# Three-kind gated attention layer with split-precision projections, norms and residual

A Trainium2 kernel in raw Bass, and a series of changes to it. Each change is traced through the code, then its result is given.

The kernel normalises 1,056 tokens, projects them tile by tile, runs sixteen attention units of three kinds, gates the result, and applies an output projection with a post norm and a residual. Every fp32 operand of a projection is split into a high and a low float32r part, and three products are summed in PSUM. Weight pieces pass through a ring of four slots: the sync queue loads `w_raw`, the scalar queue makes `w_hi`, the vector queue makes `w_lo`, and the tensor queue multiplies; `raw_in`, `hi_made`, `lo_made` and `piece_used` order the ring. Gated rows leave `gT` for the DRAM scratch `mixed_d` and come back into `act_lo`, where they are split again for `out_mm`. The output stage runs eight chunks, four column pieces for each of two token groups, with sixteen weight pieces per chunk.

## The inputs

The reference program's inputs, by name, type and shape:

~~~text
x_prompt: float32 [1, 1024, 2048]
x_sample: float32 [1, 32, 2048]
cache_a_k: float32 [1, 1, 512, 12, 64]
cache_a_v: float32 [1, 1, 512, 12, 64]
cache_b_k: float32 [1, 1, 128, 4, 64]
cache_b_v: float32 [1, 1, 128, 4, 64]
cache_c_k: float32 [1, 1, 512, 8, 64]
cache_c_v: float32 [1, 1, 512, 8, 64]
norm_pre: float32 [1, 2048]
norm_post: float32 [1, 2048]
w_in: float32 [1, 2048, 7168]
w_out: float32 [1, 2048, 2048]
attn_sinks: float32 [1, 12]
rel_bias: float32 [1, 8, 257]
~~~

## The kernel

This version passes the check below. Parts that the changes do not touch are left out, as marked.

~~~python
from contextlib import ExitStack
import concourse.bass as bass
import numpy as np
from concourse import mybir
F32, F32R, BF16 = mybir.dt.float32, mybir.dt.float32r, mybir.dt.bfloat16
ALU, ACT, AX = mybir.AluOpType, mybir.ActivationFunctionType, mybir.AxisListType
P = 128
D = 2048
KT = D // P
SEQ, DEC, PAST = 1024, 32, 512
TOK = SEQ + DEC
GROUPS = 3
GN = TOK // GROUPS
DH = 64
CHUNK = 64
H_A, H_B, H_BKV, H_C = 12, 12, 4, 8
W_A, W_B, KV_B, W_C = H_A * DH, H_B * DH, H_BKV * DH, H_C * DH
NA, NB, NC = H_A // 2, H_BKV // 2, H_C // 2
REP = H_B // H_BKV
WINDOW, CLIP = 128, 128
EPS = 1e-6
SCALE = DH ** -0.5
NEG = -1e30
E_CAP = 2.0 ** 60
A_Q, A_K, A_V, A_G = 0, W_A, 2 * W_A, 3 * W_A
B_Q = 4 * W_A
B_K, B_V, B_G = B_Q + W_B, B_Q + W_B + KV_B, B_Q + W_B + 2 * KV_B
C_Q = B_G + W_B
C_K, C_V, C_G = C_Q + W_C, C_Q + 2 * W_C, C_Q + 3 * W_C
PIECE = 512
RING = 4
TT = SEQ // P
UNITS = [("a", i, 0) for i in range(NA)] + [("c", c, 0) for c in range(NC)] + [("b", b, r) for b in range(NB) for r in range(REP)]
NU = len(UNITS)
KV = [{"a": i, "c": NA + i, "b": NA + NC + i}[kind] for kind, i, _ in UNITS]
NEW_KV = [u == 0 or KV[u] != KV[u - 1] for u in range(NU)]
SIDE = [(REP * i + r) % 2 for _, i, r in UNITS]
# ... lines 38 to 47 left out
TILE, FIRST = tile_table()
TILES = len(TILE)
TILE_OF = {t: n for n, t in enumerate(TILE)}
HALVED = [what in "qg" and UNITS[u][0] == "b" for what, u in TILE]
RAW = [16 * sum(1 + HALVED[t] for t in range(T + 1)) for T in range(TILES)]
TICKS = 12 * (TILES - 1)
SLOT = [12 * (FIRST[u] - 1) for u in range(NU)]
SLOT_LEN = [b - a for a, b in zip(SLOT, SLOT[1:] + [TICKS + 1])]
STORED = [16 * sum(1 + (UNITS[v][0] == "b") for v in range(u + 1)) for u in range(NU)]
A_STEPS = [s for m in range(4, TT) for s in ((m, PAST, P * (m - 3)), (m, 0, PAST))]
A_STEPS += [(m, 0, P * (m + 1)) for m in range(4)] + [(TT, 0, PAST + DEC)]
STEPS = {"a": len(A_STEPS), "c": TT + 1, "b": TT + 1}
STEP0 = [sum(STEPS[UNITS[v][0]] for v in range(u)) for u in range(NU + 1)]
HEADS = 2 * (TT + 1)
PV_OF = {"a": len(A_STEPS), "c": TT + 1, "b": TT + 1}
# ... lines 63 to 66 left out
A_GROUP_END, BAND_GROUP_END = (7, 11, 12), (3, 7, 8)
def step_starts(u):
    kind, i, r = UNITS[u]
    n = STEPS[kind]
    begin, end = {"a": (0, 48), "c": (5 if i == 0 else 2, 47)}.get(kind, (0, SLOT_LEN[u]))
    if (kind, i, r) == ("b", 0, 0):
        begin = 6
    return [SLOT[u] + begin + (end - begin) * x // n + 0.5 for x in range(n)]
START = [step_starts(u) for u in range(NU)]
def next_start(u, i):
    if i < len(START[u]):
        return START[u][i]
    if UNITS[u][0] == "b" and u + 1 < NU:
        return START[u + 1][i - len(START[u])]
    return START[u][-1] + 1.4 * (i + 1 - len(START[u]))
def turn_at(u, i):
    kind = UNITS[u][0]
    if kind != "b":
        return START[u][i] + {"a": 5, "c": 3}[kind]
    return next_start(u, i + 1) + 0.01
# ... lines 87 to 97 left out
def group_end_at(u, k):
    return values_at(u, (A_GROUP_END if UNITS[u][0] == "a" else BAND_GROUP_END)[k])
def unit_end_at(u):
    return group_end_at(u, 2)
ALL_STARTS = [s for u in range(NU) for s in START[u]]
def before_next_step(at):
    earlier, later = [s for s in ALL_STARTS if s < at + 1.2], [s for s in ALL_STARTS if s >= at + 1.2]
    if earlier:
        at = max(at, earlier[-1] + 4.0)
    return later[0] - 1.2 if later and later[0] < at + 6 else at
TURNS = {}
# ... lines 109 to 115 left out
USES = sorted([(START[u][i], (u, i)) for u in range(NU) for i in range(STEPS[UNITS[u][0]])] + [(at, k) for k, at in TURNS.items()])
SINGLE_STARTS = [s for u in range(NU) if UNITS[u][0] != "c" for s in START[u]]
SETS, SET_USE, Z_COUNT = {}, {}, {}
# ... lines 119 to 133 left out
    return sorted(plan, key=lambda e: e[0])
def pace(u, i):
    return 2.0 if UNITS[u][0] == "c" else min(2.0, 0.75 * (next_start(u, i + 1) - START[u][i]))
def out_piece_at(pos):
    return TICKS - 12 + 3 * pos + 3.0
def mixed_at(n):
    stored = [max(unit_end_at(u), gate_at(u) + 2.3) + 1.7 for u in (NU - 2, NU - 1)]
    return (TICKS - 8.9, TICKS - 8.8, TICKS - 5.9, TICKS - 2.9, TICKS + 0.1, max(TICKS + 0.2, stored[0]), stored[1])[n]
def piece_at(T, q):
    return 12 * (T - 2) + 3 * q + 3.0
def act_plan():
    plan = [(piece_at(T, q) + 3.4, "hi", T, q) for T in range(1, TILES) for q in range(4)]
    for u in range(NU):
        kind = UNITS[u][0]
        for i in range(STEPS[kind]):
            s, w = START[u][i], turn_at(u, i)
            if kind == "a":
                plan += [(s + 0.7, "exp", u, i), (s + 1.7, "ln", u, i), (w - 0.9, "weights", u, i)]
            else:
                plan.append((s + 0.65 * pace(u, i), "softmax", u, i))
            plan.append((w + (0.25 * pace(u, i) if kind == "b" else 0.5), "turned", u, i))
        plan += [(gate_at(u) - 0.7 + 1.2 * n, "gate", u, n) for n in range(3)]
        if kind == "b":
            plan += [(group_end_at(u, k) + 0.6, "keep", u, k) for k in range(3)]
    plan += [(at + 0.6, what, u, 0) for (what, u), at in TURNS.items()]
    for pos in range(4):
        plan += [(out_piece_at(pos) + 3.4, "out_hi", 0, pos), (mixed_at(LOAD_OF[KORD[pos]]) + 2.6 + 0.6 * pos, "mixed_hi", 0, pos)]
    return sorted(plan, key=lambda e: e[0])
def gate_at(u):
    return SLOT[u] + 14.0
def bias_at(u):
    kind, i, r = UNITS[u]
    if kind == "c":
        return unit_end_at(u - 1) + 0.3 if i == 0 else START[u - 1][-1] + 1.6
    if i == 0 and r < 2:
        return unit_end_at(NA + NC - 1) + 0.3 + 0.1 * r
    return START[u - 2][-1] + 1.2
# ... lines 171 to 191 left out
def sp_plan():
    plan = [(piece_at(T, q), "piece", T, q) for T in range(1, TILES) for q in range(4)]
    for u in range(NU):
        if NEW_KV[u]:
            plan += [(TURNS["keys", u] + 1.6, "store_keys", u, 0), (TURNS["values", u] + 1.6, "store_values", u, 0),
                     (TURNS["rows", u] + 1.4, "store_rows", u, 0),
                     (SLOT[u] + 3.0, "cache_keys", u, 0), (SLOT[u] + 4.0, "cache_values", u, 0)]
        if UNITS[u][0] != "a":
            plan.append((bias_at(u), "bias", u, 0))
        plan.append((max(unit_end_at(u), gate_at(u) + 2.3) + 1.6, "store_mixed", u, 0))
    plan += [(out_piece_at(pos), "out_piece", 0, pos) for pos in range(4)]
    plan += [(mixed_at(n), "load_mixed", 0, n) for n in range(len(MIXED_LOADS))]
    return sorted(plan, key=lambda e: e[0])
KORD = [0, 1, 2, 3, 4, 5, 6, 7, 8, 12, 13, 14, 15, 9, 10, 11]
MIXED_LOADS = ((0, 1), (1, 4), (4, 8), (8, 9), (12, 16), (9, 10), (10, 12))
LOAD_OF = {k: n for n, (a, b) in enumerate(MIXED_LOADS) for k in range(a, b)}
TOKSETS = ((0, 1, 2, 3), (4, 5, 6, 7, 8))
NCH = D // PIECE
LAST_PIECES = 4
LEAD = 3
P3 = 4 * TILES
CHUNKS = [(g, n) for g in range(2) for n in range(NCH)]
TILES_BEFORE = [sum(len(TOKSETS[g]) for g, _ in CHUNKS[:c]) for c in range(len(CHUNKS) + 1)]
def build(nc, x_prompt, x_sample, cache_a_k, cache_a_v, cache_b_k, cache_b_v, cache_c_k, cache_c_v,
          norm_pre, norm_post, w_in, w_out, attn_sinks, rel_bias, alibi,
          y_prompt, y_sample, ak_p, av_p, ak_s, av_s, bk_p, bv_p, bk_s, bv_s, ck_p, cv_p, ck_s, cv_s):
    ctx = ExitStack()
    with ctx:
        ORIGIN, FLOATS = 16512, 53060
        ctx.enter_context(nc.sbuf_tensor("whole", [P, FLOATS], F32))
        at = [0]
        def place(name, shape, dt, floats, offset=None):
            if offset is None:
                offset = at[0]
                at[0] += floats
                assert at[0] <= FLOATS, at[0]
            return nc.alloc_sbuf_tensor_at(name, shape, dt, offset=ORIGIN + 4 * offset)
        def sem(name):
            return ctx.enter_context(nc.semaphore(name))
        ACT_N = KT * TOK
# ... lines 232 to 282 left out
        ps = ctx.enter_context(nc.psum_tensor("ps", [P, 8 * 512], F32))
        def bank(b, n=512, r=P, c=0):
            return ps[0:r, 512 * b + c:512 * b + c + n]
        def z_bank(key):
            return 3 + 2 * SETS[key][0]
        def head_bank(u, i, h):
            return 3 + 2 * h if UNITS[u][0] == "c" else z_bank((u, i)) + h
        def wait_turned(eng, key):
            for side in SETS[key]:
                eng.wait_ge(set_free[side], SET_USE[key, side])
        X = 3
        O_BANK = 7
        mixed_d = nc.dram_tensor("mixed_scratch", (D, TOK), F32, kind="Internal").ap()
        ext_d = nc.dram_tensor("rel_ext", (H_C, 384), F32, kind="Internal")
        toep_d = nc.dram_tensor("rel_toeplitz", (H_C, P, 2 * P), F32, kind="Internal").ap()
# ... lines 298 to 313 left out
        wt_done, pv_done = sem("wt_done"), sem("pv_done")
        gate_exp, gate_capped, gate_ln, gate_sum, gate_sig, gate_made, mix_made, mix_stored = sem("gate_exp"), sem("gate_capped"), sem("gate_ln"), sem("gate_sum"), sem("gate_sig"), sem("gate_made"), sem("mix_made"), sem("mix_stored")
        o_kept = sem("o_kept")
        c_bias_in, b_bias_in = sem("c_bias_in"), [sem("b_bias_in0"), sem("b_bias_in1")]
        bias_made = sem("bias_made")
        mixed_in = [sem(f"mixed_in{i}") for i in range(len(MIXED_LOADS))]
        mx_hi, mx_lo = sem("mx_hi"), sem("mx_lo")
        post_in = [sem("post_in0"), sem("post_in1")]
        y_done, y_sq, y_out = sem("y_done"), sem("y_sq"), sem("y_out")
        yv_sum, yv_var, yv_std, yv_rstd = (sem(n) for n in ("yv_sum", "yv_var", "yv_std", "yv_rstd"))
        res_in = [sem("res_in0"), sem("res_in1")]
        late_res_in = [sem(f"late_res_in{i}") for i in range(5)]
        fin_made, y_stored, late_stored = sem("fin_made"), sem("y_stored"), sem("late_stored")
        w_in_v = w_in[0].rearrange("(k p) c -> p k c", p=P)
        w_out_v = w_out[0].rearrange("(k p) c -> p k c", p=P)
        CONSTS = 9
        PARTS_OUT = {"a": ((PAST, SEQ), (0, PAST), (SEQ, TOK)), "c": ((0, PAST), (PAST, SEQ), (SEQ, TOK))}
        PARTS_OUT["b"] = PARTS_OUT["c"]
        def step_no(u, i):
            return STEP0[u] + i + 1
        def band_no(u, i):
            return BAND0[u] + i + 1
        def head_no(u, t):
            return HEAD0[u] + t + 1
        def pv_no(u, n):
            return PV0[u] + n + 1
        def late_res(j):
            return (res_hi, res_lo)[j // 2][:, 8 * (j % 2):8 * (j % 2) + 8, P:3 * P]
        def mix_no(u, k):
            return 3 * u + k + 1 if u < B0 else 3 * B0 + u - B0 + 1
        def kept_no(u, k):
            return 3 * (u - B0) + k + 1
        def rows_of(t):
            return P if t < TT else DEC
        def blocks_of(u, m):
            kind = UNITS[u][0]
            if m < TT:
                n = m + 1 if kind == "a" else min(m + 1, 2 if kind == "b" else 5)
                return [(None, m + 1 - n + c, P) for c in range(n)]
            return [(c, None, P) for c in range(1 if kind == "b" else 4)] + [(None, TT, DEC)]
        def unit_cols(what, u):
            kind, i, r = UNITS[u]
            base = {"a": dict(q=A_Q, k=A_K, v=A_V, g=A_G), "b": dict(q=B_Q, k=B_K, v=B_V, g=B_G),
                    "c": dict(q=C_Q, k=C_K, v=C_V, g=C_G)}[kind][what]
            if kind == "b" and what in "qg":
                h0 = 2 * REP * i + r
                return [base + DH * h0, base + DH * (h0 + REP)]
            return [base + P * i]
        def caches_of(u):
            kind, i, r = UNITS[u]
            return {"a": (cache_a_k, cache_a_v), "b": (cache_b_k, cache_b_v), "c": (cache_c_k, cache_c_v)}[kind]
        def cache_blocks(u):
            return 1 if UNITS[u][0] == "b" else 4
        def units_of(kv):
            return [u for u in range(NU) if KV[u] == kv]
        def half_of(j, half):
            tt = TOKSETS[1][j]
            rows = rows_of(tt)
            o = y[0:rows, j, 1024 * half:1024 * half + 1024]
            if tt < TT:
                return o.rearrange("p (k c) -> p k c", c=256), late_res(j)[:, 4 * half:4 * half + 4, :]
            return o, x_res[half][0:rows, :]
        block = ctx.enter_context(nc.Block())
        @block.sync
        def _(sp):
            def in_piece(T, q):
# ... lines 380 to 382 left out
                elif T:
                    sp.wait_ge(proj_done, 3 * T)
                dst = w_raw[:, q, :].rearrange("p (k c) -> p k c", k=4)
                cols = unit_cols(what, u)
# ... lines 387 to 389 left out
            def cache_in(u, which):
                n = cache_blocks(u)
                src = caches_of(u)[which][0, 0].rearrange("(b p) h d -> p b (h d)", p=P)
                i = UNITS[u][1]
                dst, s = ((kc, kc_in), (vc, vc_in))[which]
                sp.dma_start(dst[:, 0:n, :], src[:, :, P * i:P * i + P]).then_inc(s, 16)
            def outputs_of(u, which):
                return {"a": ((ak_p, ak_s), (av_p, av_s)), "b": ((bk_p, bk_s), (bv_p, bv_s)),
                        "c": ((ck_p, ck_s), (cv_p, cv_s))}[UNITS[u][0]][which]
            def store_prompt(u, which):
                kind, i, r = UNITS[u]
                keep = {"a": SEQ, "b": WINDOW, "c": PAST}[kind]
                src, s = ((k_nat, k_stored), (v_nat[KV[u] % 2], v_stored))[which]
                sp.dma_start(outputs_of(u, which)[0][0, 0].rearrange("(b p) h d -> p b (h d)", p=P)[:, :, P * i:P * i + P],
                             src[:, (SEQ - keep) // P:8, :]).then_inc(s, 16)
            def store_sample(u, which):
                kind, i, r = UNITS[u]
                total = {"a": DEC, "b": WINDOW, "c": PAST}[kind]
                src, s = ((k_nat, k_stored), (v_nat[KV[u] % 2], v_stored))[which]
                sp.dma_start(outputs_of(u, which)[1][0, 0].rearrange("t h d -> t (h d)")[total - DEC:total, P * i:P * i + P],
                             src[0:DEC, 8, :]).then_inc(s, 16)
# ... lines 411 to 425 left out
                    sp.wait_ge(s_biased, HEAD0[u - 1])
                for s in (0, 1):
                    h = h0 + REP * s
                    sp.dma_start(b_bias[side][:, s, :], alibi[h]).then_inc(b_bias_in[side], 16)
                    sp.dma_start(sink_in[side][:, s:s + 1], attn_sinks[0, h:h + 1].partition_broadcast(P)).then_inc(b_bias_in[side], 16)
            def store_mixed(u):
                kind, i, r = UNITS[u]
                sp.wait_ge(mix_made, mix_no(u, 2))
                h0 = 2 * REP * i + r
                rows = {"a": [P * i], "b": [W_A + DH * h0, W_A + DH * (h0 + REP)], "c": [W_A + W_B + P * i]}[kind]
                n = P // len(rows)
                for s, row in enumerate(rows):
                    sp.dma_start(mixed_d[row:row + n, :], gT[n * s:n * s + n, :]).then_inc(mix_stored, 16)
            for t in range(TT + 1):
                if t >= 3:
                    sp.wait_ge(xt_done, 4 * (t - 3) + 4)
                if t < TT:
# ... lines 443 to 450 left out
            sp.wait_ge(ext_made, 2)
            sp.dma_start(ext_d.ap(), ext).then_inc(ext_out, 16)
            sp.wait_ge(ext_out, 16)
            sp.dma_start(toep_d, bass.AP(ext_d, P - 1, [[384, H_C], [-1, P], [1, 2 * P]])).then_inc(toep_out, 16)
            sp.wait_ge(x_lo, 4 * (TT + 1))
            sp.wait_ge(toep_out, 16)
            def out_piece(c, pos):
                g, n = CHUNKS[c]
                pc = P3 + KT * c + pos
                if pos >= RING:
                    sp.wait_ge(piece_used, 3 * TILES + (KT - 1) * c + pos - 3)
                elif c == 0 and pos < 3:
                    sp.wait_ge(piece_used, 3 * TILES - 2 + pos)
                elif c == 0:
                    sp.wait_ge(proj_done, 3 * TILES)
                elif pos < 3:
                    sp.wait_ge(piece_used, 3 * TILES + (KT - 1) * c - 2 + pos)
                else:
                    sp.wait_ge(y_done, TILES_BEFORE[c])
                sp.dma_start(w_raw[:, pc % RING, :], w_out_v[:, KORD[pos], PIECE * n:PIECE * n + PIECE]).then_inc(raw_in[pc % RING], 16)
            def mixed_load(n):
                k0, k1 = MIXED_LOADS[n]
                q = (k1 - 1) // 4
                if q < 3:
                    sp.wait_ge(piece_used, 3 * (TILES - 1) + q + 1)
                else:
                    sp.wait_ge(proj_done, 3 * TILES)
                if k0 == 9:
                    sp.wait_ge(mix_stored, STORED[NU - 2])
                elif k0 == 10:
                    sp.wait_ge(mix_stored, STORED[NU - 1])
                else:
                    sp.wait_ge(mix_stored, STORED[NU - 4])
                sp.dma_start(act_lo[:, k0:k1, :].bitcast(F32),
                             mixed_d[P * k0:P * k1, :].rearrange("(k p) t -> p k t", p=P)).then_inc(mixed_in[n], 16)
            for _, what, u, n in sp_plan():
                if what == "piece":
# ... lines 488 to 509 left out
                elif what == "out_piece":
                    out_piece(0, n)
                elif what == "load_mixed":
                    mixed_load(n)
            def gain_chunk(c):
                n = CHUNKS[c][1]
                if c >= 2:
                    sp.wait_ge(y_out, TILES_BEFORE[c - 1])
                sp.dma_start(post_gain[c % 2], norm_post[0, PIECE * n:PIECE * n + PIECE].partition_broadcast(P)).then_inc(post_in[c % 2], 16)
            def late_residual(j):
                tt = TOKSETS[1][j]
                if tt < TT:
                    sp.wait_ge(y_done, TILES_BEFORE[NCH])
                    sp.dma_start(late_res(j), x_prompt[0, P * tt:P * tt + P, :].rearrange("p (k c) -> p k c", c=256)).then_inc(late_res_in[j], 16)
                else:
                    sp.wait_ge(fin_made, 2 * len(TOKSETS[0]))
                    sp.dma_start(x_res_all[0:DEC, :], x_sample[0]).then_inc(late_res_in[j], 16)
            def residual(e):
                if e >= 2:
                    sp.wait_ge(fin_made, e - 1)
                tt, half = divmod(e, 2)
                c = slice(1024 * half, 1024 * half + 1024)
                if tt < TT:
                    sp.dma_start(x_res[half], x_prompt[0, P * tt:P * tt + P, c]).then_inc(res_in[half], 16)
                else:
                    sp.dma_start(x_res[half][0:DEC, :], x_sample[0, :, c]).then_inc(res_in[half], 16)
            for c, (g, n) in enumerate(CHUNKS):
                gain_chunk(c)
                for pos in range(RING, KT):
                    out_piece(c, pos)
                    if c == NCH and pos >= 8:
                        residual(pos - 8)
                    if c == NCH + 1 and pos in (7, 9, 11, 13):
                        late_residual(pos // 2 - 3)
                if c + 1 < len(CHUNKS):
                    for pos in range(RING):
                        out_piece(c + 1, pos)
            late_residual(4)
            for j, tt in enumerate(TOKSETS[1]):
                for half in (0, 1):
                    c = slice(1024 * half, 1024 * half + 1024)
# ... lines 551 to 556 left out
        def _(pe):
# ... lines 558 to 578 left out
            def project(T, n):
# ... lines 580 to 585 left out
                if q == 3:
                    last.then_inc(proj_done, 1)
                elif g == GROUPS - 1:
                    last.then_inc(piece_used, 1)
            def first_project(g):
                pe.wait_ge(x_lo, 4 * (3 * g + 3))
                for q in range(4):
                    pe.wait_ge(lo_made, q + 1)
                    last = product(g, q)
                    if q == 3:
                        last.then_inc(proj_done, 1)
                    elif g == GROUPS - 1:
                        last.then_inc(piece_used, 1)
            def set_ready(key):
                for side in SETS[key]:
                    if SET_USE[key, side] > 1:
                        pe.wait_ge(set_free[side], SET_USE[key, side] - 1)
            def operands_in(u):
                pe.wait_ge(proj_out, 3 * TILE_OF["q", u] + 3)
            def cached_keys_in(u):
                u0 = units_of(KV[u])[0]
                wait_turned(pe, ("cache", u0))
            def values_in(u):
                u0 = units_of(KV[u])[0]
                wait_turned(pe, ("values", u0))
            def cached_values_in(u):
                u0 = units_of(KV[u])[0]
                wait_turned(pe, ("rows", u0))
                pe.wait_ge(vc_in, 16 * (KV[u] + 1))
# ... lines 615 to 672 left out
            def value_rows(u, blk, h):
                cached, own, keys = blk
                hp = slice(DH * h, DH * h + DH)
                return vc[:, cached, hp] if own is None else v_nat[KV[u] % 2][:, own, hp]
            def o_free(u, n):
                ends = A_GROUP_END if UNITS[u][0] == "a" else BAND_GROUP_END
                k = next(k for k in range(3) if n <= ends[k])
                if n == (0 if k == 0 else ends[k - 1] + 1) and 3 * u + k:
                    last_u, last_k = divmod(3 * u + k - 1, 3)
                    if last_u < B0:
                        pe.wait_ge(mix_made, mix_no(last_u, last_k))
                    else:
                        pe.wait_ge(o_kept, kept_no(last_u, last_k))
# ... lines 686 to 728 left out
            def turn_blocks(zb, src):
                for n in range(8):
                    last = nc.tensor.transpose(bank(zb + n // 4, P, P, P * (n % 4)), src[:, P * n:P * n + P], ident[:, :])
                last.then_inc(z_ready, 1)
            def out_mm(c, pos, j):
                g, n = CHUNKS[c]
                k, s = KORD[pos], TILES_BEFORE[c] + j
                slot = (P3 + KT * c + pos) % RING
                if pos == 0 and s >= 8:
                    pe.wait_ge(y_out, s - 7)
                elif pos == 0 and s < 3:
                    pe.wait_ge(proj_out, 3 * (TILES - 1) + s + 1)
                t0 = TOK * k + P * TOKSETS[g][j]
                th, tl = act_hi_t[:, t0:t0 + P], act_lo_t[:, t0:t0 + P]
                mm(bank(s % 8), th, w_hi[:, slot, :], start=(pos == 0), stop=False)
                mm(bank(s % 8), th, w_lo[:, slot, :], start=False, stop=False)
                last = mm(bank(s % 8), tl, w_hi[:, slot, :], start=False, stop=(pos == KT - 1))
                if pos == KT - 1:
                    last.then_inc(y_done, 1)
                elif j == len(TOKSETS[g]) - 1:
                    last.then_inc(piece_used, 1)
            pe.wait_ge(consts, CONSTS)
            for t in range(TT + 1):
# ... lines 752 to 755 left out
            for _, what, u, n in pe_plan():
# ... lines 757 to 798 left out
                elif what == "output":
                    pe.wait_ge(mx_lo, n + 1)
                    pe.wait_ge(lo_made, P3 + n + 1)
                    for j in range(3):
                        out_mm(0, n, j)
            pe.wait_ge(o_kept, kept_no(NU - 1, 2))
            wait_turned(pe, (NU - 1, STEPS["b"] - 2))
            wait_turned(pe, (NU - 1, STEPS["b"] - 1))
            for pos in range(LEAD):
                out_mm(0, pos, 3)
            for c, (g, n) in enumerate(CHUNKS):
# ... lines 810 to 813 left out
                        pe.wait_ge(mx_lo, pos + 1)
                    pe.wait_ge(lo_made, P3 + KT * c + pos + 1)
                    for j in range(tiles):
                        out_mm(c, pos, j)
                for j in range(tiles):
                    for pos in range(KT - by_tile, KT):
                        if j == 0:
                            pe.wait_ge(lo_made, P3 + KT * c + pos + 1)
                        out_mm(c, pos, j)
        @block.scalar
        def _(act):
            fn = nc.scalar.activation
            def x_std_of(t):
                rows = rows_of(t)
                act.wait_ge(x_in[t % 3], 16 * (t // 3 + 1))
                fn(squares_x[0:rows, :], x_t[t % 3][0:rows, :], ACT.Square, accum_out=ssq[0:rows, t:t + 1]).then_inc(x_sq, 1)
                act.wait_ge(x_var, t + 1)
                fn(std_x[0:rows, t % 3:t % 3 + 1], var[0:rows, t:t + 1], ACT.Sqrt).then_inc(x_std, 1)
            def x_high(t):
                rows = rows_of(t)
                for g in range(4):
                    act.wait_ge(xt_done, 4 * t + g + 1)
                    fn(act_hi[:, 4 * g:4 * g + 4, P * t:P * t + rows],
                       bank(X + g, 4 * rows).rearrange("p (k t) -> p k t", k=4), ACT.Copy).then_inc(x_hi, 1)
            def high(T, q):
                act.wait_ge(raw_in[q], RAW[T])
                fn(w_hi[:, q, :], w_raw[:, q, :], ACT.Copy).then_inc(hi_made, 1)
            x_std_of(0)
            for t in range(TT + 1):
# ... lines 843 to 848 left out
            act.preload_act_table_set("natural_log_exp_and_others")
            def stick_view(ap, u, i):
                m, k0, w = A_STEPS[i]
                if m < TT:
                    return ap[:, 0:2 * w].rearrange("p (h k) -> p h k", h=2)
                return ap[0:2 * DEC, 0:w]
            def z_view(u, i):
                m, k0, w = A_STEPS[i]
                zb = z_bank((u, i))
                if m < TT:
                    return ps[:, 512 * zb:512 * zb + 1024].rearrange("p (h k) -> p h k", h=2)[:, :, 0:w]
                return ps[0:2 * DEC, 512 * zb:512 * zb + w]
# ... lines 861 to 912 left out
            def out_high(c, pos):
                pc = P3 + KT * c + pos
                act.wait_ge(raw_in[pc % RING], RAW[TILES - 1] + 16 * (pc // 4 - TILES + 1))
                fn(w_hi[:, pc % RING, :], w_raw[:, pc % RING, :], ACT.Copy).then_inc(hi_made, 1)
            def mixed_hi(pos):
                k = KORD[pos]
                act.wait_ge(mixed_in[LOAD_OF[k]], 16)
                fn(act_hi[:, k, :], act_lo[:, k, :].bitcast(F32), ACT.Copy).then_inc(mx_hi, 1)
            for _, what, u, n in act_plan():
                key = (what, u)
# ... lines 923 to 945 left out
                elif what == "gate":
                    if n == 0:
                        act.wait_ge(proj_out, 3 * TILE_OF["g", u] + 3)
                        fn(tmp, gT, ACT.Exp, scale=-1.0).then_inc(gate_exp, 1)
                    elif n == 1:
                        act.wait_ge(gate_capped, u + 1)
# ... lines 952 to 955 left out
                elif what == "keep":
                    a, b = PARTS_OUT["b"][n]
                    act.wait_ge(pv_done, pv_no(u, BAND_GROUP_END[n]))
                    if u > B0:
                        act.wait_ge(mix_made, mix_no(u - 1, 2))
                    fn(oT[:, a:b], bank(O_BANK, b - a), ACT.Copy).then_inc(o_kept, 1)
                elif what == "keys":
                    act.wait_ge(z_ready, Z_COUNT[key])
                    if KV[u]:
                        act.wait_ge(k_stored, 32 * KV[u])
                    fn(k_nat[:, 0:8, :], ps[:, 512 * z_bank(key):512 * z_bank(key) + 1024].rearrange("p (b c) -> p b c", b=8),
                       ACT.Copy).then_inc(set_free[SETS[key][0]], 1)
                elif what == "values":
                    act.wait_ge(z_ready, Z_COUNT[key])
# ... lines 970 to 972 left out
                    fn(v_nat[KV[u] % 2][:, 0:8, :], ps[:, 512 * z_bank(key):512 * z_bank(key) + 1024].rearrange("p (b c) -> p b c", b=8),
                       ACT.Copy).then_inc(set_free[SETS[key][0]], 1)
                elif what == "rows":
                    act.wait_ge(z_ready, Z_COUNT[key])
# ... lines 977 to 980 left out
                    fn(k_nat[0:DEC, 8, :], bank(z_bank(key), P, DEC), ACT.Copy)
                    fn(v_nat[KV[u] % 2][0:DEC, 8, :], bank(z_bank(key), P, DEC, P), ACT.Copy).then_inc(set_free[SETS[key][0]], 1)
                elif what == "cache":
                    act.wait_ge(z_ready, Z_COUNT[key])
                    n_keys = P * cache_blocks(u)
                    fn(kcT[:, 0:n_keys], bank(z_bank(key), n_keys), ACT.Copy).then_inc(set_free[SETS[key][0]], 1)
            def std_of(tt):
                rows = rows_of(tt)
                act.wait_ge(yv_var, tt + 1)
                fn(std_y[0:rows, tt:tt + 1], var_y[0:rows, tt:tt + 1], ACT.Sqrt).then_inc(yv_std, 1)
            def squares(c, j):
                g, n = CHUNKS[c]
                s, tt = TILES_BEFORE[c] + j, TOKSETS[g][j]
                rows = rows_of(tt)
                act.wait_ge(y_done, s + 1)
                fn(y[0:rows, j, PIECE * n:PIECE * n + PIECE], bank(s % 8, 512, rows), ACT.Square,
                   accum_out=ssq_y[0:rows, 4 * tt + n:4 * tt + n + 1]).then_inc(y_sq, 1)
            def following_high(c, pos):
                if pos + RING < KT:
                    out_high(c, pos + RING)
                elif c + 1 < len(CHUNKS):
                    out_high(c + 1, pos + RING - KT)
            act.wait_ge(k_stored, 32 * (NA + NB + NC))
            act.wait_ge(v_stored, 32 * (NA + NB + NC))
            for c, (g, n) in enumerate(CHUNKS):
# ... lines 1006 to 1012 left out
                    following_high(c, pos)
                    if c == 0 and pos + 4 < KT:
                        mixed_hi(pos + 4)
                    if c == NCH and pos == 0:
                        for tt in TOKSETS[0]:
                            std_of(tt)
                for j in range(0 if last_chunk else 1, tiles):
                    squares(c, j)
                    if last_chunk and j:
                        std_of(TOKSETS[1][j - 1])
                if last_chunk:
                    std_of(TOKSETS[1][-1])
                following_high(c, KT - 1)
        @block.vector
        def _(dve):
# ... lines 1028 to 1054 left out
            def x_low(t):
                rows = rows_of(t)
                for g in range(4):
                    dve.wait_ge(x_hi, 4 * t + g + 1)
                    v.tensor_tensor(act_lo[:, 4 * g:4 * g + 4, P * t:P * t + rows],
                                    bank(X + g, 4 * rows).rearrange("p (k t) -> p k t", k=4),
                                    act_hi[:, 4 * g:4 * g + 4, P * t:P * t + rows].bitcast(F32),
                                    ALU.subtract).then_inc(x_lo, 1)
            def low(pc):
                slot = pc % RING
                dve.wait_ge(hi_made, pc + 1)
                v.tensor_tensor(w_lo[:, slot, :], w_raw[:, slot, :], w_hi[:, slot, :].bitcast(F32), ALU.subtract).then_inc(lo_made, 1)
            x_scale(0)
            for t in range(TT + 1):
# ... lines 1069 to 1074 left out
            def tile_out(T, g):
# ... lines 1076 to 1078 left out
                if what == "g" and g == 0:
                    if u:
                        dve.wait_ge(mix_stored, STORED[u - 1])
                dve.wait_ge(proj_done, 3 * T + g + 1)
                if what != "q":
                    v.tensor_copy(d, bank(g, GN)).then_inc(proj_out, 1)
# ... lines 1085 to 1093 left out
            def make_gate(u, n):
# ... lines 1095 to 1097 left out
                elif n == 1:
                    dve.wait_ge(gate_ln, u + 1)
                    v.scalar_tensor_tensor(tmp, gT, -1.0, tmp, ALU.mult, ALU.max).then_inc(gate_sum, 1)
                else:
                    dve.wait_ge(gate_sig, u + 1)
                    v.tensor_tensor(gT, gT, tmp, ALU.mult).then_inc(gate_made, 1)
            def mix(u, k):
                kind = UNITS[u][0]
                dve.wait_ge(gate_made, u + 1)
                if kind == "b":
                    dve.wait_ge(o_kept, kept_no(u, 2))
                    v.tensor_tensor(gT, oT, gT, ALU.mult).then_inc(mix_made, 1)
                    return
                a, b = PARTS_OUT[kind][k]
                dve.wait_ge(pv_done, pv_no(u, (A_GROUP_END if kind == "a" else BAND_GROUP_END)[k]))
                v.tensor_tensor(gT[:, a:b], bank(O_BANK, b - a), gT[:, a:b], ALU.mult).then_inc(mix_made, 1)
            def stick_chain(u, i):
                m, k0, w = A_STEPS[i]
# ... lines 1116 to 1121 left out
                else:
                    z, both = ps[0:2 * DEC, 512 * zb:512 * zb + w], s[0:2 * DEC, 0:w]
                v.tensor_tensor(both, z, both, ALU.max).then_inc(sp_ready, 1)
                dve.wait_ge(sp_ready, no)
                first = k0 + w == P * (m + 1) or m == TT
# ... lines 1127 to 1133 left out
                if first and k0:
                    v.tensor_copy(carry[:, 2 * (m % 2):2 * (m % 2) + 2], both[:, :, 0]).then_inc(carry_ready, 1)
                    dve.wait_ge(carry_ready, 4 * u + m - 3)
                v.tensor_tensor(both, z, both, ALU.subtract).then_inc(t_ready, 1)
            def biased(u, i):
                kind = UNITS[u][0]
# ... lines 1140 to 1172 left out
            def make_bias(u):
# ... lines 1174 to 1181 left out
                else:
                    dve.wait_ge(b_bias_in[SIDE[u]], 64 * ((REP * i + r) // 2 + 1))
                    last = v.tensor_scalar(neg_sink[SIDE[u]], sink_in[SIDE[u]], -1.0, None, ALU.mult)
                last.then_inc(bias_made, 1)
# ... lines 1186 to 1188 left out
            def mixed_lo(pos):
                k = KORD[pos]
                dve.wait_ge(mx_hi, pos + 1)
                v.tensor_tensor(act_lo[:, k, :], act_lo[:, k, :].bitcast(F32), act_hi[:, k, :].bitcast(F32),
                                ALU.subtract).then_inc(mx_lo, 1)
            for _, what, u, n in dve_plan():
                if what == "lo":
# ... lines 1196 to 1220 left out
            def with_gain(c, j):
                g, n = CHUNKS[c]
                s = TILES_BEFORE[c] + j
                rows = rows_of(TOKSETS[g][j])
                dve.wait_ge(post_in[c % 2], 16 * (c // 2 + 1))
                dve.wait_ge(y_sq, s + 1)
                v.tensor_tensor(y[0:rows, j, PIECE * n:PIECE * n + PIECE], bank(s % 8, 512, rows),
                                post_gain[c % 2][0:rows, :], ALU.mult).then_inc(y_out, 1)
            def variance(tt):
                vy = var_y[0:rows_of(tt), tt:tt + 1]
                v.tensor_reduce(vy, ssq_y[0:rows_of(tt), 4 * tt:4 * tt + 4], AX.X, ALU.add).then_inc(yv_sum, 1)
                dve.wait_ge(yv_sum, tt + 1)
                v.tensor_scalar(vy, vy, 1.0 / D, EPS, ALU.mult, ALU.add).then_inc(yv_var, 1)
            def scale_of(tt):
                dve.wait_ge(yv_std, tt + 1)
                refined_rstd(std_y[0:rows_of(tt), tt:tt + 1], var_y[0:rows_of(tt), tt:tt + 1], yv_rstd, tt)
            def finish(j, half):
                tt = TOKSETS[0][j]
                if half == 0:
                    scale_of(tt)
                cols = slice(1024 * half, 1024 * half + 1024)
                dve.wait_ge(y_out, TILES_BEFORE[NCH - 1] + j + 1)
                dve.wait_ge(res_in[half], 16 * (j + 1))
                v.scalar_tensor_tensor(y[:, j, cols], y[:, j, cols], std_y[:, tt:tt + 1], x_res[half], ALU.mult, ALU.add).then_inc(fin_made, 1)
            def finish_late(j):
                tt = TOKSETS[1][j]
                scale_of(tt)
                dve.wait_ge(y_out, TILES_BEFORE[2 * NCH - 1] + j + 1)
                dve.wait_ge(late_res_in[j], 16)
                for half in (0, 1):
                    o, r = half_of(j, half)
                    v.scalar_tensor_tensor(o, o, std_y[0:rows_of(tt), tt:tt + 1], r, ALU.mult, ALU.add).then_inc(fin_made, 1)
            def following_low(c, pos):
                if KT * c + pos + RING < KT * len(CHUNKS):
                    low(P3 + KT * c + pos + RING)
            for c, (g, n) in enumerate(CHUNKS):
                tiles = len(TOKSETS[g])
                last_chunk = c + 1 == len(CHUNKS)
                for pos in range(KT - 1):
                    if pos == KT - 2 and not last_chunk:
                        with_gain(c, 0)
                    following_low(c, pos)
                    if c == 0 and pos + 4 < KT:
                        mixed_lo(pos + 4)
                    if c == NCH and 4 <= pos < 4 + 2 * len(TOKSETS[0]):
                        finish((pos - 4) // 2, pos % 2)
                for j in range(0 if last_chunk else 1, tiles):
                    with_gain(c, j)
                    if last_chunk:
                        variance(TOKSETS[1][j])
                        if j:
# ... lines 1272 to 1279 left out
        def _(pool):
            gp = nc.gpsimd
            gp.dma_start(tab, rel_bias[0]).then_inc(rel_in, 16)
            gp.memset(ident[:, :], 0.0).then_inc(consts, 1)
            gp.memset(ident_b[:, :], 0.0).then_inc(consts, 1)
            gp.memset(mask_b[:, :], NEG).then_inc(consts, 1)
            gp.memset(mask_s[:, :], NEG).then_inc(consts, 1)
            pool.wait_ge(consts, 4)
            for m in (ident, ident_b):
                gp.affine_select(out=m[:, :], in_=m[:, :], compare_op=ALU.not_equal, fill=1.0, base=0,
                                 pattern=[[-1, P]], channel_multiplier=1).then_inc(consts, 1)
            gp.affine_select(out=mask_b[:, :], in_=mask_b[:, :], compare_op=ALU.is_ge, fill=0.0, base=0,
                             pattern=[[1, P]], channel_multiplier=-1).then_inc(consts, 1)
            gp.affine_select(out=mask_s[:, :], in_=mask_s[:, :], compare_op=ALU.is_ge, fill=0.0, base=DEC,
                             pattern=[[1, DEC]], channel_multiplier=-1).then_inc(consts, 1)
            pool.wait_ge(consts, 8)
            gp.affine_select(out=mask_s[0:DEC, :], in_=mask_s[0:DEC, :], compare_op=ALU.is_ge, fill=0.0, base=0,
                             pattern=[[1, DEC]], channel_multiplier=-1).then_inc(consts, 1)
            gp.memset(mask_c[:, :], 0.0).then_inc(consts, 1)
            pool.wait_ge(consts, CONSTS + 1)
            gp.memset(mask_c[0:64, 7 * CHUNK:8 * CHUNK], NEG).then_inc(consts, 1)
            pool.wait_ge(consts, CONSTS + 2)
            gp.memset(mask_c[64:128, 0:CHUNK], NEG).then_inc(consts, 1)
            pool.wait_ge(consts, CONSTS + 3)
            for cache, out, n in ((cache_b_k, bk_s, WINDOW), (cache_b_v, bv_s, WINDOW), (cache_c_k, ck_s, PAST), (cache_c_v, cv_s, PAST)):
                gp.dma_start(out[0, 0, 0:n - DEC].rearrange("t h d -> t (h d)"),
                             cache[0, 0, DEC:n].rearrange("t h d -> t (h d)")).then_inc(cache_moved, 16)
            for tt in TOKSETS[0]:
                pool.wait_ge(fin_made, 2 * tt + 2)
                gp.dma_start(y_prompt[0, P * tt:P * tt + P, :], y[:, tt, :]).then_inc(y_stored, 16)
            pool.wait_ge(y_stored, 16 * len(TOKSETS[0]))
            pool.wait_ge(late_stored, 32 * len(TOKSETS[1]))
            pool.wait_ge(k_stored, 32 * (NA + NB + NC))
            pool.wait_ge(v_stored, 32 * (NA + NB + NC))
            pool.wait_ge(cache_moved, 64)
def alibi_table():
    def geometric(m):
        start = 2.0 ** (-8.0 / m)
        return [start ** (i + 1) for i in range(m)]
# ... lines 1319 to 1325 left out
_INS = ['x_prompt', 'x_sample', 'cache_a_k', 'cache_a_v', 'cache_b_k', 'cache_b_v', 'cache_c_k', 'cache_c_v',
        'norm_pre', 'norm_post', 'w_in', 'w_out', 'attn_sinks', 'rel_bias']
_OUTS = [(1, SEQ, D), (1, DEC, D), (1, 1, SEQ, H_A, DH), (1, 1, SEQ, H_A, DH), (1, 1, DEC, H_A, DH), (1, 1, DEC, H_A, DH),
         (1, 1, WINDOW, H_BKV, DH), (1, 1, WINDOW, H_BKV, DH), (1, 1, WINDOW, H_BKV, DH), (1, 1, WINDOW, H_BKV, DH),
         (1, 1, PAST, H_C, DH), (1, 1, PAST, H_C, DH), (1, 1, PAST, H_C, DH), (1, 1, PAST, H_C, DH)]
def kernel(**inputs):
# ... lines 1332 to 1335 left out
    for name in _INS + ['alibi']:
        a = alibi_table() if name == 'alibi' else np.ascontiguousarray(inputs[name])
        arrays[f"in_{name}_dram"] = a
        args.append(nc.dram_tensor(f"in_{name}_dram", a.shape, mybir.dt.from_np(a.dtype), kind="ExternalInput").ap())
    for i, shape in enumerate(_OUTS):
        args.append(nc.dram_tensor(f"out_{i}_dram", shape, F32, kind="ExternalOutput").ap())
# ... lines 1342 to 1345 left out
~~~

## The check

Each version is built for the chip and then run in the instruction-level simulator with its race detector on. The run must end, and the outputs must be finite and agree with the reference within bounds. A version can fail by a data race (a PSUM bank conflict among them), a semaphore race, a deadlock, NaN or inf, wrong values, a read of memory that it has not written, or a refusal by the build. The simulator fills memory that was never written with NaN and refuses most reads of bytes that still belong to an earlier tile.

## Change 1, to the kernel above

This one passes the check and is taken as given; a later change starts from it.

~~~diff
--- before.py
+++ after.py
@@ -137,8 +137,7 @@
 def out_piece_at(pos):
     return TICKS - 12 + 3 * pos + 3.0
 def mixed_at(n):
-    stored = [max(unit_end_at(u), gate_at(u) + 2.3) + 1.7 for u in (NU - 2, NU - 1)]
-    return (TICKS - 8.9, TICKS - 8.8, TICKS - 5.9, TICKS - 2.9, TICKS + 0.1, max(TICKS + 0.2, stored[0]), stored[1])[n]
+    return (TICKS - 8.9, TICKS - 8.8, TICKS - 5.9, TICKS - 2.9, TICKS + 0.1, TICKS + 0.2)[n]
 def piece_at(T, q):
     return 12 * (T - 2) + 3 * q + 3.0
 def act_plan():
@@ -198,9 +197,10 @@
                      (SLOT[u] + 3.0, "cache_keys", u, 0), (SLOT[u] + 4.0, "cache_values", u, 0)]
         if UNITS[u][0] != "a":
             plan.append((bias_at(u), "bias", u, 0))
-        plan.append((max(unit_end_at(u), gate_at(u) + 2.3) + 1.6, "store_mixed", u, 0))
+        if u < NU - 1:
+            plan.append((max(unit_end_at(u), gate_at(u) + 2.3) + 1.6, "store_mixed", u, 0))
     plan += [(out_piece_at(pos), "out_piece", 0, pos) for pos in range(4)]
-    plan += [(mixed_at(n), "load_mixed", 0, n) for n in range(len(MIXED_LOADS))]
+    plan += [(mixed_at(n), "load_mixed", 0, n) for n in range(len(MIXED_LOADS) - 1)]
     return sorted(plan, key=lambda e: e[0])
 KORD = [0, 1, 2, 3, 4, 5, 6, 7, 8, 12, 13, 14, 15, 9, 10, 11]
 MIXED_LOADS = ((0, 1), (1, 4), (4, 8), (8, 9), (12, 16), (9, 10), (10, 12))
@@ -317,6 +317,7 @@
         c_bias_in, b_bias_in = sem("c_bias_in"), [sem("b_bias_in0"), sem("b_bias_in1")]
         bias_made = sem("bias_made")
         mixed_in = [sem(f"mixed_in{i}") for i in range(len(MIXED_LOADS))]
+        last_stored = sem("last_stored")
         mx_hi, mx_lo = sem("mx_hi"), sem("mx_lo")
         post_in = [sem("post_in0"), sem("post_in1")]
         y_done, y_sq, y_out = sem("y_done"), sem("y_sq"), sem("y_out")
@@ -366,6 +367,11 @@
             return 1 if UNITS[u][0] == "b" else 4
         def units_of(kv):
             return [u for u in range(NU) if KV[u] == kv]
+        def mixed_rows(u):
+            kind, i, r = UNITS[u]
+            h0 = 2 * REP * i + r
+            rows = {"a": [P * i], "b": [W_A + DH * h0, W_A + DH * (h0 + REP)], "c": [W_A + W_B + P * i]}[kind]
+            return rows, P // len(rows)
         def half_of(j, half):
             tt = TOKSETS[1][j]
             rows = rows_of(tt)
@@ -429,11 +435,8 @@
                     sp.dma_start(b_bias[side][:, s, :], alibi[h]).then_inc(b_bias_in[side], 16)
                     sp.dma_start(sink_in[side][:, s:s + 1], attn_sinks[0, h:h + 1].partition_broadcast(P)).then_inc(b_bias_in[side], 16)
             def store_mixed(u):
-                kind, i, r = UNITS[u]
                 sp.wait_ge(mix_made, mix_no(u, 2))
-                h0 = 2 * REP * i + r
-                rows = {"a": [P * i], "b": [W_A + DH * h0, W_A + DH * (h0 + REP)], "c": [W_A + W_B + P * i]}[kind]
-                n = P // len(rows)
+                rows, n = mixed_rows(u)
                 for s, row in enumerate(rows):
                     sp.dma_start(mixed_d[row:row + n, :], gT[n * s:n * s + n, :]).then_inc(mix_stored, 16)
             for t in range(TT + 1):
@@ -477,8 +480,6 @@
                     sp.wait_ge(proj_done, 3 * TILES)
                 if k0 == 9:
                     sp.wait_ge(mix_stored, STORED[NU - 2])
-                elif k0 == 10:
-                    sp.wait_ge(mix_stored, STORED[NU - 1])
                 else:
                     sp.wait_ge(mix_stored, STORED[NU - 4])
                 sp.dma_start(act_lo[:, k0:k1, :].bitcast(F32),
@@ -513,6 +514,8 @@
                     mixed_load(n)
             def gain_chunk(c):
                 n = CHUNKS[c][1]
+                if c == 0:
+                    sp.wait_ge(mix_made, mix_no(NU - 1, 2))
                 if c >= 2:
                     sp.wait_ge(y_out, TILES_BEFORE[c - 1])
                 sp.dma_start(post_gain[c % 2], norm_post[0, PIECE * n:PIECE * n + PIECE].partition_broadcast(P)).then_inc(post_in[c % 2], 16)
@@ -534,9 +537,10 @@
                 else:
                     sp.dma_start(x_res[half][0:DEC, :], x_sample[0, :, c]).then_inc(res_in[half], 16)
             for c, (g, n) in enumerate(CHUNKS):
-                gain_chunk(c)
                 for pos in range(RING, KT):
                     out_piece(c, pos)
+                    if pos == 9:
+                        gain_chunk(c)
                     if c == NCH and pos >= 8:
                         residual(pos - 8)
                     if c == NCH + 1 and pos in (7, 9, 11, 13):
@@ -1304,6 +1308,16 @@
             for cache, out, n in ((cache_b_k, bk_s, WINDOW), (cache_b_v, bv_s, WINDOW), (cache_c_k, ck_s, PAST), (cache_c_v, cv_s, PAST)):
                 gp.dma_start(out[0, 0, 0:n - DEC].rearrange("t h d -> t (h d)"),
                              cache[0, 0, DEC:n].rearrange("t h d -> t (h d)")).then_inc(cache_moved, 16)
+            pool.wait_ge(mix_made, mix_no(NU - 1, 2))
+            rows, n = mixed_rows(NU - 1)
+            for s, row in enumerate(rows):
+                gp.dma_start(mixed_d[row:row + n, :], gT[n * s:n * s + n, :]).then_inc(last_stored, 16)
+            pool.wait_ge(last_stored, 16 * len(rows))
+            pool.wait_ge(mix_stored, STORED[NU - 2])
+            pool.wait_ge(proj_done, 3 * TILES)
+            k0, k1 = MIXED_LOADS[-1]
+            gp.dma_start(act_lo[:, k0:k1, :].bitcast(F32),
+                         mixed_d[P * k0:P * k1, :].rearrange("(k p) t -> p k t", p=P)).then_inc(mixed_in[-1], 16)
             for tt in TOKSETS[0]:
                 pool.wait_ge(fin_made, 2 * tt + 2)
                 gp.dma_start(y_prompt[0, P * tt:P * tt + P, :], y[:, tt, :]).then_inc(y_stored, 16)
~~~

## Change 2, to the kernel above

~~~diff
--- before.py
+++ after.py
@@ -207,7 +207,8 @@
 LOAD_OF = {k: n for n, (a, b) in enumerate(MIXED_LOADS) for k in range(a, b)}
 TOKSETS = ((0, 1, 2, 3), (4, 5, 6, 7, 8))
 NCH = D // PIECE
-LAST_PIECES = 4
+LATE = 4
+LAST_PIECES = LATE + RING
 LEAD = 3
 P3 = 4 * TILES
 CHUNKS = [(g, n) for g in range(2) for n in range(NCH)]
~~~

The change adds `LATE = 4` and sets `LAST_PIECES` to `LATE + RING`, so the last chunk handles its final eight pieces tile by tile instead of its final four. Two things are to be checked: whether a ring slot shared by two of those eight pieces keeps the earlier one until all tiles have read it, and whether the waits on `piece_used` and `lo_made` can all be met in the new order.

The last chunk has c = 7 and slot = pos % 4, so pieces 8 and 12 share slot 0, and likewise up to 11 and 15. `out_piece(7, 12)` waits for `piece_used` at `3 * TILES + (KT - 1) * c + pos - 3`, which is 3 * TILES + 114. Chunks 0 to 6 leave the count at 3 * TILES + 105, and pieces 0 to 7, taken piece by piece, raise it to 3 * TILES + 113. The next increment is made by `out_mm(7, 8, 4)`, so piece 8 stays in its slot until all five tiles have read it.

The loads of pieces 8 to 11 await 110 to 113 above 3 * TILES, and all four are met. Tile 0 then runs pos 8 to 15 before tile 1 starts, and at pos 12 it waits for `lo_made` at P3 + 125.

That count needs `low`, which needs `out_high`, which needs the load of piece 12, which needs tile 4's product on piece 8. The product stands behind tile 0 on the same tensor queue. Each waits for the next, and the kernel deadlocks.

Verdict: it deadlocks.

Result: the version deadlocked.

~~~text
DeadlockException: Deadlock detected!
simulate(): machine quiescent with 57 timeline(s) still parked — deadlock:
  core 0 I-1099: parked on SemWait { wait: SyncWait { sync_type: semaphore, id: 124, ant_name: Some("piece_used"), wait_mode: sem_ge_imm, wait_value: Some(282), wait_reg: None }, receive_overhead_ns: 0 }
  core 0 I-15159: parked on DeviceAcquire { device: Engine { engine: PE, component: WAIT_STAGE }, role: OTHER, parts: DeviceParts { mask: 65535, mode: 0 } }
  core 0 I-15159: parked on SemWait { wait: SyncWait { sync_type: semaphore, id: 123, ant_name: Some("lo_made"), wait_mode: sem_ge_imm, wait_value: Some(349), wait_reg: None }, receive_overhead_ns: 29 }
  core 0 I-15160: parked on DeviceAcquire { device: Engine { engine: PE, component: WAIT_STAGE }, role: OTHER, parts: DeviceParts { mask: 65535, mode: 0 } }
[cut]
~~~

## Change 3, to the kernel above

~~~diff
--- before.py
+++ after.py
@@ -207,7 +207,8 @@
 LOAD_OF = {k: n for n, (a, b) in enumerate(MIXED_LOADS) for k in range(a, b)}
 TOKSETS = ((0, 1, 2, 3), (4, 5, 6, 7, 8))
 NCH = D // PIECE
-LAST_PIECES = 4
+LATE = 8
+LAST_PIECES = LATE + RING
 LEAD = 3
 P3 = 4 * TILES
 CHUNKS = [(g, n) for g in range(2) for n in range(NCH)]
@@ -317,6 +318,8 @@
         c_bias_in, b_bias_in = sem("c_bias_in"), [sem("b_bias_in0"), sem("b_bias_in1")]
         bias_made = sem("bias_made")
         mixed_in = [sem(f"mixed_in{i}") for i in range(len(MIXED_LOADS))]
+        late_in = [sem(f"late_in{i}") for i in range(LATE)]
+        late_hi, late_lo = sem("late_hi"), sem("late_lo")
         mx_hi, mx_lo = sem("mx_hi"), sem("mx_lo")
         post_in = [sem("post_in0"), sem("post_in1")]
         y_done, y_sq, y_out = sem("y_done"), sem("y_sq"), sem("y_out")
@@ -343,6 +346,10 @@
             return 3 * u + k + 1 if u < B0 else 3 * B0 + u - B0 + 1
         def kept_no(u, k):
             return 3 * (u - B0) + k + 1
+        def late_part(t, i):
+            return t[:, 4 * (i % 4):4 * (i % 4) + 4, 3 * P * (i // 4):3 * P * (i // 4) + P]
+        def piece_view(ap):
+            return ap.rearrange("p (k c) -> p k c", c=P)
         def rows_of(t):
             return P if t < TT else DEC
         def blocks_of(u, m):
@@ -524,6 +531,11 @@
                 else:
                     sp.wait_ge(fin_made, 2 * len(TOKSETS[0]))
                     sp.dma_start(x_res_all[0:DEC, :], x_sample[0]).then_inc(late_res_in[j], 16)
+            def late_piece(i):
+                sp.wait_ge(y_done, TILES_BEFORE[NCH])
+                g, n = CHUNKS[-1]
+                sp.dma_start(late_part(res_lo, i),
+                             piece_view(w_out_v[:, KORD[KT - LATE + i], PIECE * n:PIECE * n + PIECE])).then_inc(late_in[i], 16)
             def residual(e):
                 if e >= 2:
                     sp.wait_ge(fin_made, e - 1)
@@ -535,12 +547,14 @@
                     sp.dma_start(x_res[half][0:DEC, :], x_sample[0, :, c]).then_inc(res_in[half], 16)
             for c, (g, n) in enumerate(CHUNKS):
                 gain_chunk(c)
-                for pos in range(RING, KT):
+                for pos in range(RING, KT if c + 1 < len(CHUNKS) else KT - LATE):
                     out_piece(c, pos)
                     if c == NCH and pos >= 8:
                         residual(pos - 8)
                     if c == NCH + 1 and pos in (7, 9, 11, 13):
                         late_residual(pos // 2 - 3)
+                    if c == NCH + 2 and pos < RING + LATE:
+                        late_piece(pos - RING)
                 if c + 1 < len(CHUNKS):
                     for pos in range(RING):
                         out_piece(c + 1, pos)
@@ -740,9 +754,13 @@
                     pe.wait_ge(proj_out, 3 * (TILES - 1) + s + 1)
                 t0 = TOK * k + P * TOKSETS[g][j]
                 th, tl = act_hi_t[:, t0:t0 + P], act_lo_t[:, t0:t0 + P]
-                mm(bank(s % 8), th, w_hi[:, slot, :], start=(pos == 0), stop=False)
-                mm(bank(s % 8), th, w_lo[:, slot, :], start=False, stop=False)
-                last = mm(bank(s % 8), tl, w_hi[:, slot, :], start=False, stop=(pos == KT - 1))
+                out, wh, wl = bank(s % 8), w_hi[:, slot, :], w_lo[:, slot, :]
+                if c + 1 == len(CHUNKS) and pos >= KT - LATE:
+                    i = pos - KT + LATE
+                    out, wh, wl = piece_view(out), late_part(act_hi, i), late_part(act_lo, i)
+                mm(out, th, wh, start=(pos == 0), stop=False)
+                mm(out, th, wl, start=False, stop=False)
+                last = mm(out, tl, wh, start=False, stop=(pos == KT - 1))
                 if pos == KT - 1:
                     last.then_inc(y_done, 1)
                 elif j == len(TOKSETS[g]) - 1:
@@ -817,8 +835,10 @@
                         out_mm(c, pos, j)
                 for j in range(tiles):
                     for pos in range(KT - by_tile, KT):
-                        if j == 0:
+                        if j == 0 and pos < KT - LATE:
                             pe.wait_ge(lo_made, P3 + KT * c + pos + 1)
+                        elif j == 0:
+                            pe.wait_ge(late_lo, pos - KT + LATE + 1)
                         out_mm(c, pos, j)
         @block.scalar
         def _(act):
@@ -995,8 +1015,11 @@
                 act.wait_ge(y_done, s + 1)
                 fn(y[0:rows, j, PIECE * n:PIECE * n + PIECE], bank(s % 8, 512, rows), ACT.Square,
                    accum_out=ssq_y[0:rows, 4 * tt + n:4 * tt + n + 1]).then_inc(y_sq, 1)
+            def late_high(i):
+                act.wait_ge(late_in[i], 16)
+                fn(late_part(act_hi, i), late_part(res_lo, i), ACT.Copy).then_inc(late_hi, 1)
             def following_high(c, pos):
-                if pos + RING < KT:
+                if pos + RING < (KT if c + 1 < len(CHUNKS) else KT - LATE):
                     out_high(c, pos + RING)
                 elif c + 1 < len(CHUNKS):
                     out_high(c + 1, pos + RING - KT)
@@ -1016,6 +1039,8 @@
                     if c == NCH and pos == 0:
                         for tt in TOKSETS[0]:
                             std_of(tt)
+                    if c == NCH + 2 and KT - LATE - 2 <= pos < KT - 2:
+                        late_high(pos - KT + LATE + 2)
                 for j in range(0 if last_chunk else 1, tiles):
                     squares(c, j)
                     if last_chunk and j:
@@ -1250,8 +1275,12 @@
                 for half in (0, 1):
                     o, r = half_of(j, half)
                     v.scalar_tensor_tensor(o, o, std_y[0:rows_of(tt), tt:tt + 1], r, ALU.mult, ALU.add).then_inc(fin_made, 1)
+            def late_low(i):
+                dve.wait_ge(late_hi, i + 1)
+                v.tensor_tensor(late_part(act_lo, i), late_part(res_lo, i), late_part(act_hi, i).bitcast(F32),
+                                ALU.subtract).then_inc(late_lo, 1)
             def following_low(c, pos):
-                if KT * c + pos + RING < KT * len(CHUNKS):
+                if KT * c + pos + RING < KT * len(CHUNKS) - LATE:
                     low(P3 + KT * c + pos + RING)
             for c, (g, n) in enumerate(CHUNKS):
                 tiles = len(TOKSETS[g])
@@ -1262,6 +1291,8 @@
                     following_low(c, pos)
                     if c == 0 and pos + 4 < KT:
                         mixed_lo(pos + 4)
+                    if c == NCH + 2 and KT - LATE - 2 <= pos < KT - 2:
+                        late_low(pos - KT + LATE + 2)
                     if c == NCH and 4 <= pos < 4 + 2 * len(TOKSETS[0]):
                         finish((pos - 4) // 2, pos % 2)
                 for j in range(0 if last_chunk else 1, tiles):
~~~

The change loads the last chunk's final eight weight pieces early through `res_lo`, splits them into `act_hi` and `act_lo`, and multiplies twelve pieces tile by tile. Two things are to be checked: whether the bytes `late_part` addresses are outside every `out_mm` operand slice still to be read, tile `TT`'s included, when written, and whether `raw_in`, `lo_made` and `late_lo` reach every awaited count.

`late_part(res_lo, 0)` covers columns 0 to 127 of blocks 0 to 3, each `TOK` = 1056 columns long. `res_lo` shares the bytes of `act_lo`: `FLOATS` has no room for it beside both activations, the rings and `y`. The write follows `out_piece(6, 4)`, whose wait is met by piece 0 of chunk 6. Its own wait, `y_done` at 16, covers the first token group only.

Tile `TT` reads `act_lo_t[:, t0:t0 + P]` from 1056 * k + 1024: 128 columns where 32 tokens remain, so 96 belong to block k + 1. `out_mm(6, 1, 4)` reads 2080 to 2207 at k = 1, and the write covers 2112 to 2239 in block 2. The waits ahead of the write stop at piece 0, so this is a data race. A chip's result would survive: those columns feed output partitions 32 to 127, and `squares` and `with_gain` read `DEC` rows.

The counts do hold. `raw_in` and `lo_made` are awaited for pieces 0 to 7, all loaded and split, and `late_lo` reaches 8.

Verdict: it fails with a data race.

Result: the version failed with a data race.

~~~text
RaceCondition: Single-core race (core 0)
WRITE(res_lo_52) without proper synchronization with prior op READ(act_lo_50) which is PE instruction #12156, but this WRITE is only synchronized with PE instructions through #12141. The current op is SDMA packets on HWDGE queue of SP (qSPDynamicHW) engines 0,1,2,3,4,5,6,7,8,9,10,11,12,13,14,15 (#537 on engine 0).
Prior Instruction I-14784 :  PE Matmult out=[dt.float32@ps_set+3072:[[4096, 128], [1, 512]]] in=[dt.float32r@w_hi_55_set+512:[[2048, 128], [1, 512]], dt.float32r@act_lo_50_set+2080:[[16992, 128], [1, 128]]] start_tensor_calc=False stop_tensor_calc=False tile_size=(128, 128) tile_position=(0, 0)  update:S[piece_used]++1
[cut]
~~~

## Change 4, on top of change 1

~~~diff
--- before.py
+++ after.py
@@ -514,8 +514,6 @@
                     mixed_load(n)
             def gain_chunk(c):
                 n = CHUNKS[c][1]
-                if c == 0:
-                    sp.wait_ge(mix_made, mix_no(NU - 1, 2))
                 if c >= 2:
                     sp.wait_ge(y_out, TILES_BEFORE[c - 1])
                 sp.dma_start(post_gain[c % 2], norm_post[0, PIECE * n:PIECE * n + PIECE].partition_broadcast(P)).then_inc(post_in[c % 2], 16)
~~~

The change removes the sync queue's wait on `mix_made` for the last unit before the first `gain_chunk`. Two things are to be checked: whether the waits in `out_piece` up to piece 9 already place the last unit's `mix` before the write to `post_gain[0]`, and whether that write touches no bytes that the gpsimd queue's store from `gT` may still be reading.

`out_piece(0, 9)` waits for `piece_used` at 3 * TILES + 6. Projections give 3 * TILES, and chunk 0 adds one per piece at its fourth tile, so the sixth comes from `out_mm(0, 5, 3)`. Before that product the tensor queue passed `pe.wait_ge(mx_lo, pos + 1)` with pos 5. The sixth `mx_lo` comes from `mixed_lo(5)`, which the vector queue runs at pos 1 of its chunk loop, behind the whole `dve_plan()` loop. The last unit's `mix` stands in that plan: `mixed_lo(14)`, at pos 10, needs `mixed_in[-1]`, which the gpsimd queue fills only after `mix_made`. VectorE's queue is strict FIFO (the Trainium skill, the PSUM page), so the last `mix` precedes the write to `post_gain[0]`. The removed wait repeated this order.

The gpsimd store from `gT` starts on that same `mix_made` count and ends with `last_stored`, which the sync queue does not await in either version. The removed wait therefore never stood between the store and the write. The write goes to `post_gain[0]`, and its order against the read of `gT` is unchanged from the passing version it starts from.

Verdict: it passes the check.

Result: the version passed the check.
